# A change to a kernel

A Trainium2 kernel in raw Bass. Each change is traced through the code before it is run; then its result is given, and at the end why.

## The inputs

From the reference program:

~~~python
D_MODEL = 1024
BATCH = 1
SEQ = 256
DEPTH = 2
D_MIX = D_MODEL
D_RG = D_MIX // 2
RG_BLOCKS = 8
RG_BLOCK_W = D_RG // RG_BLOCKS
CONV_W = 4
RG_C = 8.0
GLA_HEADS = 4
GLA_VD = D_MIX - D_RG
GLA_KD = GLA_VD // 2
GLA_DK = GLA_KD // GLA_HEADS
GLA_DV = GLA_VD // GLA_HEADS
GLA_RANK = 16
GLA_TAU = 16.0
GLA_CHUNK = 64
D_IN = 2 * D_RG + 2 * GLA_KD + 2 * GLA_VD + GLA_RANK
D_FF = 2816
N_EXPERTS = 8
TOP_K = 2
N_DENSE = (DEPTH + 1) // 2
N_MOE = DEPTH // 2
EPS = 1e-6
DEPTH_2 = 1
GRID_W = 64
CTX_LEN = 256
HEAD_DIM = 64
A_HEADS = 4
R_HEADS = 4
R_DK = 64
R_DV = 128
A_QK = A_HEADS * 2 * HEAD_DIM
A_V = A_HEADS * 2 * HEAD_DIM
R_QK = R_HEADS * R_DK
R_V = R_HEADS * R_DV
D_IN_2 = 2 * A_QK + A_V + 2 * R_QK + 2 * R_V
D_MIX_2 = A_V + R_V
Q_BLOCK = 128
RET_CHUNK = 128
ROPE_BASE = 10000.0
N_EXPERTS_2 = 64
N_GROUPS = 8
TOPK_GROUPS = 4
TOP_K_2 = 8
D_EXPERT = D_MODEL // 4
D_SHARED = D_MODEL // 4
ROUTED_SCALE = 2.5
MOE_BLOCK = 128
NORM_EPS = 1e-6
_drawn_inputs = setup_inputs
def setup_inputs(seed=0):
    out = dict(first_inputs(seed))
    for name, value in second_inputs(seed + 1).items():
        if name != "x":
            out[name + "_2"] = value
    return out
def setup_inputs(seed=0):
    import zlib
    import numpy as np
    out = dict(_drawn_inputs(seed))
    spreads = {}
    factors = {'rg_ba': 31.975,
     'rg_bx': 6.36,
     'lambda_q2_2': 3.128,
     'lambda_k2_2': 8.0,
     'dattn_norm_g_2': 3.303,
     'ret_norm_g_2': 3.69}
    for name, (base, spread) in spreads.items():
        noise = np.random.default_rng([zlib.crc32(name.encode()), seed]).standard_normal(out[name].shape)
        drawn = base * np.exp(spread * noise) if base else spread * noise
        out[name] = __import__('jax').numpy.asarray(drawn.astype(out[name].dtype))
    for name, factor in factors.items():
        out[name] = (out[name] * factor).astype(out[name].dtype)
    return out
~~~

## The kernel

This version passes the check below. Parts that the changes do not touch are left out, as marked.

~~~python
from contextlib import ExitStack
import concourse.bass as bass
from concourse import mybir
F32 = mybir.dt.float32
U32 = mybir.dt.uint32
ALU = mybir.AluOpType
ACT = mybir.ActivationFunctionType
AX = mybir.AxisListType.X
P = 128
T = 256
TT = T // P
D = 1024
KD = D // P
CW = 256
RING = 9
U = RING // 3
LAYERS = 2
# ... lines 18 to 20 left out
FF = 2816
# ... lines 22 to 25 left out
E1, STEPS1, A1 = 8, FF // CW, 2 * T
E2, A2 = 64, 8 * T
# ... lines 28 to 31 left out
V_ADAB, V_G1, V_G2 = 0, 48, 56
# ... lines 33 to 70 left out
def build(nc, A, cst, rel, out):
    with ExitStack() as ctx:
        def sb(name, shape, dt=F32):
            return ctx.enter_context(nc.sbuf_tensor(name, shape, dt))
        sems = {}
        def sem(name):
            if name not in sems:
                sems[name] = ctx.enter_context(nc.semaphore(name))
            return sems[name]
        SLOT = KD * CW
        arena = sb("arena", [P, RING * SLOT + 11264 + 3 * 2048])
        TMP = arena[:, RING * SLOT:RING * SLOT + 11264]
        o3 = RING * SLOT + 11264
        mixf, Dretf, sqf = (arena[:, o3 + 2048 * n:o3 + 2048 * (n + 1)] for n in range(3))
        mixT = mixf.rearrange("p (k t) -> p k t", k=KD)
        Dret = Dretf.rearrange("p (h t) -> p h t", h=HEADS)
        sq = sqf.rearrange("p (k t) -> p k t", k=KD)
        xT = sb("xT", [P, KD, T])
        hcat = sb("hcat", [P, KD, 2 * T])
        hT = hcat[:, :, 0:T]
        hflat = hcat[:, :, :].rearrange("p k t -> p (k t)")
        C = sb("C", [P, C_N])
        VT = sb("VT", [P, 3, P])
        VN = sb("VN", [P, 3, P])
        rstd = sb("rstd", [P, T])
        ffn_s = sb("ffn_s", [P, 2, T])
        ffn_a = sb("ffn_a", [P, 2, T])
# ... lines 98 to 104 stand in the diff
        wx_bd = sb("wx_bd", [P, 4, P])
        wg2 = sb("wg2", [16, T])
        hn = sb("hn", [P, TT, D])
        rank_t = sb("rank_t", [P, TT, E2])
        meta = sb("meta", [P, 2, E2], mybir.dt.int32)
        ident = C[:, C_ID:C_ID + P]
        B = [ctx.enter_context(nc.psum_tensor(f"B{i}", [P, 512], F32)) for i in range(8)]
# ... lines 112 to 132 left out
        hT1 = hflat[:, 0:2048].rearrange("p (k t) -> p k t", k=KD)
# ... lines 134 to 167 left out
        PTs = ffn_g[:, 2:4, :]
        def cols(w, c0):
            return w.rearrange("(k p) f -> p k f", p=P)[:, :, c0:c0 + CW]
        WIN1 = [1024, 1280, 0, 256, 1536, 1792, 2048, 2304, 512, 768]
        WIN2 = [1536, 1792, 2048, 2304, 512, 768, 1024, 1280, 0, 256, 2560, 2816]
        stream, uses, last_in = [], [0] * RING, [None] * RING
        n_plain = [0]
        def add(what, release, slot=None):
            if slot is None:
                slot = (stream[-1]["slot"] + 1) % RING if stream else 0
            uses[slot] += 1
            stream.append(dict(what=what, release=release, slot=slot, use=uses[slot], before=last_in[slot]))
            last_in[slot] = len(stream) - 1
        def plain(w, c0):
# ... lines 182 to 187 stand in the diff
        def steps_of(ph, n, first_slot=None, wrap=None):
            mark(ph)
            for s in range(n):
                for part in range(3):
                    slot = None if wrap is None else (first_slot + 3 * wrap(s) + part) % (3 * 3 if ph == "f1" else 6)
# ... lines 193 to 202 stand in the diff
            mark(f"wout{l}")
# ... lines 204 to 221 stand in the diff
        def ffn_weights(ph, s):
            if ph == "f0":
                w1, w3, w2, c = A["ffn_w1"][0], A["ffn_w3"][0], A["ffn_w2"][0], s
            elif ph == "f1":
                e, c = s
                w1, w3, w2 = A["moe_w1"][0][e], A["moe_w3"][0][e], A["moe_w2"][0][e]
            elif ph == "sh":
                w1, w3, w2, c = A["shared_w1_2"][0], A["shared_w3_2"][0], A["shared_w2_2"][0], 0
            else:
                w1, w3, w2, c = A["exp_w1_2"][0][s], A["exp_w3_2"][0][s], A["exp_w2_2"][0][s], 0
            v1, v3 = (w.rearrange("(k p) f -> p k f", p=P) for w in (w1, w3))
            v2_ = w2.rearrange("(c k p) n -> c p k n", p=P, k=2)
            if isinstance(c, int):
                return v1[:, :, c * CW:(c + 1) * CW], v3[:, :, c * CW:(c + 1) * CW], v2_[c]
            return v1[:, :, bass.ts(c, CW)], v3[:, :, bass.ts(c, CW)], v2_[c]
        def slot_view(n):
            return arena[:, stream[n]["slot"] * SLOT:(stream[n]["slot"] + 1) * SLOT]
        def piece(n):
            return slot_view(n).rearrange("p (k f) -> p k f", k=KD)
        def piece_down(n):
            return slot_view(n).rearrange("p (k f) -> p k f", k=2)
        def arrived(eng, n, later=0):
# ... lines 244 to 249 stand in the diff
            def load(n):
                p = stream[n]
                if p["before"] is not None:
                    name, value = stream[p["before"]]["release"]
                    sp.wait_ge(sem(name), value)
                if isinstance(p["what"], tuple):
                    ph, s, part = p["what"]
                    dst = piece_down(n) if part == 2 else piece(n)
                    src = ffn_weights(ph, (s // STEPS1, s % STEPS1) if ph == "f1" else s)[part]
                else:
                    dst, src = piece(n), p["what"]
                sp.dma_start(dst, src).then_inc(piece_sem[p["slot"]], 16)
            def load_loop(ph, count, step):
                n0 = marks[ph][0]
                tiles = 2 * step(0, 0)[1]
                pieces = tiles // 2 * 3
                for n in range(n0, n0 + pieces):
                    load(n)
                with sp.Fori(1, count) as i:
                    for n in range(n0 + pieces, n0 + 2 * pieces):
                        name, value = stream[stream[n]["before"]]["release"]
                        sp.wait_ge(sem(name), i * tiles + (value - tiles))
                        part = (n - n0) % 3
# ... lines 273 to 287 stand in the diff
            sp.dma_start(out.rearrange("b (a p) d -> p (b a) d", p=P),
                         hflat[:, 0:2048].rearrange("p (a d) -> p a d", a=TT)).then_inc(sem("stored"), 16)
# ... lines 290 to 292 left out
        def _(pool):
            nc.gpsimd.memset(ones[:], 1.0).then_inc(sem("ones_ready"), 1)
# ... lines 295 to 299 left out
            for l in range(LAYERS):
                rows(l, V_ADAB, A["ada_b"][l].rearrange("(a p) -> a p", p=P))
                rows(l, V_G1, A["norm_mix_g"][l].rearrange("(a p) -> a p", p=P))
                rows(l, V_G2, A["norm_ffn_g"][l].rearrange("(a p) -> a p", p=P))
# ... lines 304 to 316 left out
            for k, name in enumerate(("ret_decay_fwd_2", "ret_decay_bwd_2")):
                pool.dma_start(small[:, 8 + 4 * k:12 + 4 * k],
                               A[name][0:1, :].to_broadcast([P, 4])).then_inc(sem("vec_in"), 16)
            for k, name in enumerate(("lambda_q1_2", "lambda_k1_2", "lambda_q2_2", "lambda_k2_2")):
                pool.dma_start(small[:, 256 + 64 * k:320 + 64 * k],
                               A[name][0:1, :].to_broadcast([P, 64])).then_inc(sem("vec_in"), 16)
            def layer_weights(l):
                s = sem("small_w_in")
                pool.dma_start(wf[:], A["w_in"][l].rearrange("(k p) f -> p k f", p=P)[:, :, 2560:2576]).then_inc(s, 16)
                pool.dma_start(wg2[:], A["gla_wg2"][l]).then_inc(s, 16)
                for bd, name in ((wa_bd, "rg_wa"), (wx_bd, "rg_wx")):
                    for half in range(2):
                        src = A[name][l].rearrange("(c b) d e -> b d c e", b=2)[half]
                        pool.dma_start(bd[64 * half:64 * half + 64, :, 64 * half:64 * half + 64],
                                       src).then_inc(s, 16)
            pool.wait_ge(sem("pool_zero"), 2)
            layer_weights(0)
            pool.dma_start(router[:, :, 0:8], A["router_w"][0].rearrange("(k p) f -> p k f", p=P)).then_inc(sem("router_in"), 16)
# ... lines 335 to 337 left out
            pool.dma_start(router[:], A["router_w_2"][0].rearrange("(k p) f -> p k f", p=P)).then_inc(sem("router_in"), 16)
            pool.dma_start(small[:, 192:256], A["router_bias_2"][0:1, :].to_broadcast([P, 64])).then_inc(sem("router_in"), 16)
# ... lines 340 to 347 left out
        def _(pe):
            mm = nc.tensor.matmul
            def transpose_in(src, half):
                for k in range(KD):
# ... lines 352 to 368 stand in the diff
                    last = mm(B[bank][:, 0:T], ones[:], sq[:, k, :], start=(k == 0), stop=(k == KD - 1))
                last.then_inc(sem("ss_ready"), 1)
            def project_T(n, bank, rhs, width=T):
                arrived(pe, n)
                w = piece(n)
                for m in range(2):
                    dst = B[bank[m]][:, 0:width] if width > T else B[bank][:, m * T:(m + 1) * T]
                    for k in range(KD):
                        last = mm(dst, w[:, k, m * P:(m + 1) * P], rhs[:, k, 0:width],
                                  start=(k == 0), stop=(k == KD - 1))
                last.then_inc(sem("plain_used"), 1)
            def project_nat(n, bank, lhs):
                arrived(pe, n)
                w = piece(n)
# ... lines 383 to 386 left out
                last.then_inc(sem("plain_used"), 1)
            def out_proj(name, banks, release):
                n0 = marks[name][0]
                for j in range(4):
# ... lines 391 to 398 left out
                    last.then_inc(sem("plain_used"), 1)
            def mixer1(l):
# ... lines 401 to 405 left out
                n0 = marks[f"win{l}"][0]
# ... lines 407 to 466 left out
                for b in range(2):
                    pe.wait_ge(sem("gla_sq_ready"), 2 * l + b + 1)
                    mm(B[b][:, :], ones[:], sqf[:, b * 512:(b + 1) * 512], start=True, stop=True).then_inc(sem("gla_ss_ready"), 1)
                pe.wait_ge(sem("mix_ready"), l + 1)
                out_proj(f"wout{l}", [4, 5, 6], lambda j: (sem("x_part"), 4 * l + 1))
# ... lines 472 to 493 left out
            def up_tile(n, m, rhs, width, later=None, bank=4):
                for part in range(2):
                    if m == 0:
                        arrived(pe, n + part, 0 if later is None else later(n + part))
                    w = piece(n + part)
                    for k in range(KD):
                        last = mm(B[bank + m][:, part * T:part * T + width], w[:, k, m * P:(m + 1) * P], rhs(k),
                                  start=(k == 0), stop=(k == KD - 1))
                last.then_inc(sem("h_ready"), 1)
            def down_tile(n, m, a_value, width, first, last_tile, later=None):
                pe.wait_ge(sem("a_ready"), a_value)
                if m == 0:
                    arrived(pe, n + 2, 0 if later is None else later(n + 2))
                w = piece_down(n + 2)
                for d in range(KD):
                    o = d * width
                    last = mm(B[o // 512][:, o % 512:o % 512 + width], w[:, m, d * P:(d + 1) * P],
# ... lines 511 to 527 stand in the diff
                    if width == 256 and half == 1:
                        pe.wait_ge(sem("heT_ready"), e * 2 + (2 * g0 + 1))
                    for kk in range(4):
                        k = 4 * half + kk
                        o = (half * 512 if width <= P else 0) + kk * width
                        for a in range(TT):
                            last = mm(B[6 + o // 512][:, o % 512:o % 512 + width], hn[:, a, k * P:(k + 1) * P],
                                      Pe[:, a, 0:width], start=(a == 0), stop=(a == 1))
                    last.then_inc(sem("he_psum"), 1)
            def experts1():
                n0, t0 = marks["f1"][0], base["f1"]
                pe.wait_ge(sem("outs_read"), 2)
                pe.wait_ge(sem("meta_ready"), 1)
                with pe.Fori(0, E1) as e:
                    c = load_meta(pe, 0, e, 1)
                    def expert(width):
                        gather(0, e, width)
                        hh = lambda k: heT[:, k * width:(k + 1) * width]
# ... lines 546 to 566 left out
            def experts2():
                n0, t0 = marks["f2"][0], base["f2"]
                def expert(e, j, i, last_one=False):
# ... lines 570 to 572 left out
                    def ups(width):
                        hh = lambda k: heT[:, k * width:(k + 1) * width]
                        pe.wait_ge(sem("heT_ready"), e * 2 + (2 * E1 + 2))
                        up_tile(n, 0, hh, width, later)
                        up_tile(n, 1, hh, width, later)
                    def downs(width):
                        pe.wait_ge(sem("outs_read"), e + (E1 + 5))
# ... lines 580 to 594 left out
            def combine_slots(b0, blocks, y, ws):
                def turn(b):
                    if b:
                        pe.wait_ge(sem("block_in"), 2 * (b0 + b))
                    else:
                        pe.wait_ge(sem("outs_read"), E1 + 2 if y is y1 else E1 + 5 + E2)
                        pe.wait_ge(sem("w_kept"), E1 if y is y1 else E1 + E2)
# ... lines 602 to 607 left out
                for b in range(blocks):
# ... lines 609 to 614 left out
                    last.then_inc(sem("block_done"), 1)
            def mixer2():
                n0 = marks["win2"][0]
# ... lines 618 to 620 left out
                for j in range(12):
# ... lines 622 to 626 left out
                    elif j == 1:
# ... lines 628 to 637 left out
                        last.then_inc(sem("plain_used"), 1)
# ... lines 639 to 645 left out
                for g in range(6):
                    if g >= 2:
                        pe.wait_ge(sem("rope_done"), g - 1)
                    for m in range(2):
                        src = [rq[:, m, :], rk[:, m, :], k2[:, m, T:], k2[:, 2 + m, T:], q2[:, m, :], q2[:, 2 + m, :]][g]
# ... lines 651 to 674 left out
                for b in range(2):
                    pe.wait_ge(sem("ret_sq"), b + 1)
                    mm(B[b][:, :], ones[:], sqf[:, b * 512:(b + 1) * 512], start=True, stop=True).then_inc(sem("ret_ss"), 1)
# ... lines 678 to 716 left out
            def att_out(h):
                pe.wait_ge(sem("aT_ready"), 2 * h + 2)
                for c in range(4):
                    vt = [2, 3, 0, 1][c]
                    last = mm(B[5 + h // 2][:, (h % 2) * T:(h % 2 + 1) * T], v2[:, vt, h * P:(h + 1) * P],
                              paT[:, h % 2, c, :], start=(c == 0), stop=(c == 3))
                last.then_inc(sem("att_o"), 1)
                if h % 2:
                    pe.wait_ge(sem("att_sq"), h // 2 + 1)
                    mm(B[7][:, :], ones[:], sqf[:, (h // 2) * 512:(h // 2 + 1) * 512], start=True, stop=True).then_inc(sem("att_ss"), 1)
# ... lines 727 to 734 left out
                transpose_in(XN[:, a * D:(a + 1) * D], a)
            pe.wait_ge(sem("c_act"), 1)
# ... lines 737 to 751 stand in the diff
                    experts1()
# ... lines 753 to 759 stand in the diff
            for a in range(TT):
                transpose_in(CN[:, a * D:(a + 1) * D], a)
            norm(6)
            mixer2()
            norm(7)
# ... lines 765 to 771 stand in the diff
            norm(8)
            pe.wait_ge(sem("h_norm"), 9)
            for a in range(TT):
                for k in range(KD):
                    last = nc.tensor.transpose(B[2 * a + k // 4][:, (k % 4) * P:(k % 4 + 1) * P],
# ... lines 777 to 783 stand in the diff
            fn = nc.scalar.activation
            count = [0]
            def link(ins):
                count[0] += 1
                ins.then_inc(sem("act_chain"), 1)
                act.wait_ge(sem("act_chain"), count[0])
            eps = small[:, 20:21]
            one = small[:, 21:22]
            def norm(n, src):
                if n >= 1:
                    act.wait_ge(sem("h_norm"), n)
                fn(sq[:, :, :], src, ACT.Square).then_inc(sem("sq_ready"), 1)
                act.wait_ge(sem("ss_ready"), n + 1)
                fn(rstd[:], B[6][:, 0:T], ACT.Sqrt, bias=eps, scale=1.0 / D).then_inc(sem("rms_ready"), 1)
# ... lines 798 to 805 stand in the diff
                    act.wait_ge(sem("hn_psum"), 2 * l + a + 1)
                    for half in range(2):
# ... lines 808 to 818 left out
            def keep_outputs(y, value, start, width):
                act.wait_ge(sem("down_done"), value)
# ... lines 821 to 825 left out
            def experts1():
                act.wait_ge(sem("meta_ready"), 1)
                t0 = base["f1"]
# ... lines 829 to 839 left out
            def experts2():
                act.wait_ge(sem("meta_ready"), 2)
                t0 = base["f2"]
# ... lines 843 to 858 left out
            def combine_slots(b0, blocks):
                for b in range(blocks):
                    act.wait_ge(sem("block_psum"), b0 + b + 1)
                    if b >= 2:
                        act.wait_ge(sem("block_done"), b0 + b - 1)
                    fn(Yn[:, b % 2, 0:512], B[4][:, :], ACT.Copy).then_inc(sem("block_in"), 1)
            def mixer1(l):
# ... lines 866 to 868 left out
                for j in range(10):
                    act.wait_ge(sem("plain_used"), W + j + 1)
# ... lines 871 to 885 left out
                    if j == 1:
                        act.wait_ge(sem("lf_ready"), l + 1)
                        for m in range(2):
                            fn(tmp1[:, m * T:(m + 1) * T], B[5][:, m * T:(m + 1) * T], ACT.Abs,
                               bias=VT[:, l, V_BG + m:V_BG + m + 1]).then_inc(sem("act_chain"), 1)
                        count[0] += 2
                        act.wait_ge(sem("act_chain"), count[0])
# ... lines 893 to 930 left out
            def mixer2():
                W = plain_at["win2"]
                for j in range(12):
                    act.wait_ge(sem("plain_used"), W + j + 1)
# ... lines 935 to 1000 left out
            act.dma_start(mixT[:, :, :].rearrange("p k t -> p (k t)"), rel).then_inc(sem("const_in"), 16)
            act.dma_start(XN.rearrange("p (a d) -> p a d", a=TT), A["x"].rearrange("b (a p) d -> p (b a) d", p=P)).then_inc(sem("x_in"), 16)
            act.wait_ge(sem("small_set"), 1)
# ... lines 1004 to 1007 left out
            fn(sview[:, 1, :], VT[:, 2, W_CC:W_CC + 8], ACT.Silu).then_inc(sem("c_act"), 1)
# ... lines 1009 to 1022 left out
            for h in range(HEADS):
                if h:
                    act.wait_ge(sem("D_ready"), h)
                for dr in range(2):
                    ins = fn(TMP[:, 4096 + dr * 512:4096 + (dr + 1) * 512], mixT[:, 2 * dr:2 * dr + 2, :].rearrange("p k t -> p (k t)"), ACT.Exp,
                             scale=small[:, 72 + 4 * dr + h:73 + 4 * dr + h])
                ins.then_inc(sem("Dexp_ready"), 1)
            for l in range(LAYERS):
                if l:
                    act.wait_ge(sem("x_ready"), 1)
                    norm(2, xT[:, :, :])
                mixer1(l)
# ... lines 1035 to 1041 stand in the diff
                    act.wait_ge(sem("top_diff"), 1)
                    fn(small[:, 400:402], small[:, 402:404], ACT.Exp).then_inc(sem("top_exp"), 1)
                    experts1()
                    combine_slots(0, A1 // P)
            act.wait_ge(sem("x_ready"), 2)
            norm(4, xT[:, :, :])
            act.wait_ge(sem("x_ready"), 3)
            act.dma_start(CN.rearrange("p (a d) -> p a d", a=TT), A["ctx_2"].rearrange("b (a p) d -> p (b a) d", p=P)).then_inc(sem("ctx_in"), 16)
            norm(5, xT[:, :, :])
            ctxT = mixT
# ... lines 1052 to 1058 left out
            norm(6, ctxT[:, :, :])
            act.wait_ge(sem("h_norm"), 7)
            mixer2()
            act.wait_ge(sem("x_part"), 12)
            norm(7, xT[:, :, :])
# ... lines 1064 to 1070 stand in the diff
            norm(8, xT[:, :, :])
            act.wait_ge(sem("stored"), 16)
        @block.vector
        def _(dve):
            V = nc.vector
            count = [0]
            def link(ins):
                count[0] += 1
                ins.then_inc(sem("dve_chain"), 1)
                dve.wait_ge(sem("dve_chain"), count[0])
# ... lines 1081 to 1085 left out
            def scale_cols(row, l, v, sc_at, dst):
                link(V.tensor_scalar(dst, modc[:, v, sc_at:sc_at + 8], 1.0, None, ALU.add))
                link(V.tensor_tensor(dst, dst, VT[:, l, row:row + 8], ALU.mult))
            def norm(n, src, dst, gain, shift=None):
                dve.wait_ge(sem("rms_ready"), n + 1)
                recip(rstd[:])
                link(V.tensor_tensor(sq[:, :, :], src, rstd[:].unsqueeze(1).to_broadcast([P, KD, T]), ALU.mult))
                for k in range(KD):
                    if shift is None:
                        ins = V.tensor_scalar(dst(k), sq[:, k, :], gain[:, k:k + 1], None, ALU.mult)
# ... lines 1096 to 1115 stand in the diff
                        dve.wait_ge(sem("he_psum"), 2 * (e + g0))
                else:
# ... lines 1118 to 1128 left out
            def experts1():
                t0 = base["f1"]
                def tiles(e):
# ... lines 1132 to 1143 left out
            def experts2():
                t0 = base["f2"]
                def tiles(e):
# ... lines 1147 to 1157 left out
            def combine_slots(b0, blocks):
                for b in range(blocks):
                    dve.wait_ge(sem("block_psum"), b0 + b + 1)
                    if b >= 2:
                        dve.wait_ge(sem("block_done"), b0 + b - 1)
                    V.tensor_copy(Yn[:, b % 2, 512:1024], B[5][:, :])
                    V.tensor_copy(PTs[:, b % 2, :], B[6][:, 0:T]).then_inc(sem("block_in"), 1)
            def places(l, E):
                for a in range(TT):
                    link(V.tensor_tensor_scan(mskx[:, a, 0:E], C[:, C_UP:C_UP + 1].to_broadcast([P, E]), msk[:, a, 0:E], 0.0,
                                              ALU.mult, ALU.add))
# ... lines 1169 to 1174 left out
                for a in range(TT):
                    link(V.scalar_tensor_tensor(out=rank[:, a, 0:E], in0=B[7][:, (2 + a) * E:(3 + a) * E], scalar=1.0,
# ... lines 1177 to 1198 stand in the diff
                link(V.memset(upad[:, :, 0:3], 0.0))
                link(V.memset(sT[:, :, :], 0.0))
                dve.wait_ge(sem("lsig_ready"), l + 1)
                for m in range(2):
                    link(V.tensor_scalar(d1[:, m * T:(m + 1) * T], B[5][:, m * T:(m + 1) * T],
                                         VT[:, l, V_BG + m:V_BG + m + 1], 0.0, ALU.add, ALU.min))
                done(V.tensor_tensor(d1, d1, tmp1, ALU.subtract), "lf_done", l + 1)
                for m in range(2):
                    link(V.tensor_tensor_scan(lfs[:, m * T:(m + 1) * T], C[:, C_SCAN:C_SCAN + T], d1[:, m * T:(m + 1) * T],
                                              0.0, ALU.mult, ALU.add))
# ... lines 1209 to 1249 left out
                for n in range(NCH - 1):
                    src = B[5 + n % 2][:, (n // 2) * T:(n // 2 + 1) * T].rearrange("p (a v) -> p a v", a=2)
                    if n == 0:
                        ins = V.tensor_copy(St[:, 0, :, :], src)
                    else:
                        for pr in range(2):
                            ins = V.scalar_tensor_tensor(out=St[:, n, pr, :], in0=St[:, n - 1, pr, :],
                                                         scalar=small[:, 128 + pr * 4 + n:129 + pr * 4 + n],
                                                         in1=src[:, pr, :], op0=ALU.mult, op1=ALU.add)
                    done(ins, "state_ready", 3 * l + n + 1)
                for b in range(2):
# ... lines 1261 to 1264 left out
                    link(V.scalar_tensor_tensor(out=g2, in0=g2, scalar=VT[:, l, V_GLAG:V_GLAG + 1],
                                                in1=sc_sig[:, s].rearrange("p (h t) -> p h t", h=2), op0=ALU.mult, op1=ALU.mult))
# ... lines 1267 to 1273 stand in the diff
                dve.wait_ge(sem("sp_exp"), 1)
                link(V.tensor_scalar(s2, y, 2.0, None, ALU.add))
# ... lines 1276 to 1279 left out
                for n in (15, 13, 11, 9, 7, 5, 3):
                    link(V.scalar_tensor_tensor(out=p, in0=p, scalar=1.0 / n, in1=s2, op0=ALU.add, op1=ALU.mult))
                link(V.scalar_tensor_tensor(out=p, in0=p, scalar=1.0, in1=s, op0=ALU.add, op1=ALU.mult))
                link(V.tensor_scalar(y, x, -1.0, 0.0, ALU.mult, ALU.max))
                link(V.scalar_tensor_tensor(out=p, in0=p, scalar=2.0, in1=y, op0=ALU.mult, op1=ALU.add))
# ... lines 1285 to 1361 left out
            def mixer2():
# ... lines 1363 to 1390 left out
                for b in range(2):
# ... lines 1392 to 1395 left out
                    link(V.scalar_tensor_tensor(out=r2, in0=r2, scalar=VT[:, 2, W_RG:W_RG + 1],
                                                in1=hflat[:, s].rearrange("p (h t) -> p h t", h=2), op0=ALU.mult, op1=ALU.mult))
                    done(V.tensor_tensor(mixT[:, 4:8, :].rearrange("p (h r) t -> p r h t", r=2)[:, b],
# ... lines 1399 to 1401 left out
                for g in range(8):
# ... lines 1403 to 1407 left out
                        combine(g - 1)
                    if g == 6:
# ... lines 1410 to 1416 stand in the diff
                link(V.reciprocal(rs, small[:, 160 + 2 * g:162 + 2 * g]))
                link(V.tensor_tensor(rs[:, 1:2], rs[:, 1:2], small[:, 188:189], ALU.mult))
# ... lines 1419 to 1421 left out
            def att_norm(b):
# ... lines 1423 to 1425 left out
                ins = V.scalar_tensor_tensor(out=mixT[:, 2 * b:2 * b + 2, :].rearrange("p k t -> p (k t)"), in0=B[5 + b][:, :],
# ... lines 1427 to 1434 left out
            link(V.tensor_copy(VT[:, 0:2, 0:V_ROWS], B[6][:, 0:2 * P].rearrange("p (l r) -> p l r", l=2)[:, :, 0:V_ROWS]))
            done(V.tensor_copy(VT[:, 2, 0:W_ROWS], B[6][:, 2 * P:2 * P + W_ROWS]), "vec_done", 1)
            link(V.tensor_copy(small[:, 0:4], VT[:, 0, V_LAM:V_LAM + 4]))
            link(V.tensor_copy(small[:, 4:8], VT[:, 1, V_LAM:V_LAM + 4]))
            V.tensor_copy(small[:, 22:23], small[:, 20:21]).then_inc(sem("small_set"), 1)
            dve.wait_ge(sem("vec_in"), NVEC)
            for k in range(2):
# ... lines 1442 to 1444 left out
                link(V.tensor_reduce(small[:, 184 + k:185 + k], v, AX, ALU.add))
            V.tensor_copy(small[:, 22:23], small[:, 20:21]).then_inc(sem("lam_dot"), 1)
            softplus()
            dve.wait_ge(sem("lam_exp"), 1)
            link(V.tensor_tensor(small[:, 188:189], small[:, 186:187], small[:, 187:188], ALU.subtract))
# ... lines 1450 to 1489 stand in the diff
                for half in range(2):
                    ins = V.tensor_copy(hflat[:, a * D + half * 512:a * D + (half + 1) * 512], B[2 * a + half][:, :])
                ins.then_inc(sem("out_tile"), 1)
_INS = [
    "x", "c", "ada_w", "ada_b", "norm_mix_g", "norm_ffn_g", "w_in", "rg_conv_w", "rg_conv_b", "rg_wa", "rg_ba", "rg_wx",
    "rg_bx", "rg_lambda", "gla_wg2", "gla_bg", "gla_norm_g", "w_out", "ffn_w1", "ffn_w3", "ffn_w2", "router_w",
    "moe_w1", "moe_w3", "moe_w2", "final_g", "c_2", "ctx_2", "c_ctx_2", "ada_w_2", "ada_b_2", "norm1_g_2", "w_in_2",
# ... lines 1497 to 1500 left out
def kernel(**inputs):
# ... lines 1502 to 1506 left out
    arrays, A = {}, {}
    for name in _INS:
# ... lines 1509 to 1512 left out
        A[name] = nc.dram_tensor(f"in_{name}", a.shape, F32, kind="ExternalInput").ap()
# ... lines 1514 to 1522 left out
~~~

## The check

Each version is built for the chip and then run in the instruction-level simulator with its race detector on. The run must end, and the outputs must be finite and agree with the reference within bounds. A version can fail by a data race, a semaphore race, a deadlock, NaN or inf, wrong values, a read of memory that it has not written, or a refusal by the build. The simulator fills memory that was never written with NaN and refuses most reads of bytes that still belong to an earlier tile. The race detector takes semaphore waits and drains, with what follows from them, as order. Queue order serves between TensorE's matmuls and transposes, except in the row-tile case below; on another engine it does not order a compute instruction's write after an earlier compute instruction's read, whatever the distance. It also counts as data races, when nothing orders them, two engines on one PSUM bank and 32-partition quadrant, reads included; two matmuls from different row tiles of one tiling mode into one bank and quadrant; and two Pool instructions in which different Q7 cores both read or both write the same 16 partitions, the cores being counted from each operand's start partition. A wait on an engine's compute instruction covers its earlier compute instructions. Most reads of SBUF or PSUM bytes last written under another tensor's name are refused, padding included.

## Change 1, to the kernel above

~~~diff
--- before.py
+++ after.py
@@ -98,7 +98,7 @@
         ffn_g = sb("ffn_g", [P, 4, T])
         ones = sb("ones", [P, P])
         small = sb("small", [P, 640])
-        modc = sb("modc", [P, 2, 48])
+        modc = sb("modc", [P, 4, 48])
         router = sb("router", [P, KD, 64])
         wf = sb("wf", [P, KD, 16])
         wa_bd = sb("wa_bd", [P, 4, P])
@@ -182,6 +182,24 @@
             n_plain[0] += 1
             add(cols(w, c0), ("plain_used", n_plain[0]))
         marks, base, tile0 = {}, {}, [0]
+        ADA_UNITS = 24 // 2
+        units = [("ada0", u) for u in range(ADA_UNITS)]
+        for u in range(ADA_UNITS):
+            units += [("ada1", u), ("ada2", 2 * u), ("ada2", 2 * u + 1)]
+        unit_pieces, n_ada = [], [0]
+        F0_STEPS = FF // CW
+        F0_UNITS = ADA_UNITS + 24
+        def add_unit():
+            name, u = units[len(unit_pieces)]
+            w = A["ada_w_2"][0] if name == "ada2" else A["ada_w"][int(name[-1])]
+            js = (u,) if name == "ada2" else (2 * u, 2 * u + 1)
+            unit_pieces.append([len(stream) + i for i in range(len(js))])
+            for j in js:
+                n_ada[0] += 1
+                add(cols(w, j * CW), ("ada_used", n_ada[0]))
+        def units_after(f):
+            upto = lambda f: min(F0_UNITS, (f * F0_UNITS + 20) // 21)
+            return range(ADA_UNITS + upto(f), ADA_UNITS + upto(f + 1))
         def mark(name):
             marks[name] = (len(stream), n_plain[0])
             base[name] = tile0[0]
@@ -193,10 +211,10 @@
                     name = "down_done" if part == 2 else "h_ready"
                     add((ph, s, part), (name, tile0[0] + 2 * s + 2), slot)
             tile0[0] += 2 * n
+        for u in range(ADA_UNITS):
+            add_unit()
+        step_at = {}
         for l in range(LAYERS):
-            mark(f"ada{l}")
-            for j in range(24):
-                plain(A["ada_w"][l], j * CW)
             mark(f"win{l}")
             for c0 in WIN1:
                 plain(A["w_in"][l], c0)
@@ -204,18 +222,26 @@
             for j in range(4):
                 plain(A["w_out"][l], j * CW)
             if l == 0:
-                steps_of("f0", 11)
+                mark("f0")
+                step_at["f0"] = []
+                for st in range(F0_STEPS):
+                    step_at["f0"].append(len(stream))
+                    for part in range(3):
+                        add(("f0", st, part), ("down_done" if part == 2 else "h_ready", 2 * st + 2))
+                    for f in (2 * st, 2 * st + 1):
+                        for _ in units_after(f):
+                            add_unit()
+                    assert len(stream) - step_at["f0"][-1] + 2 <= RING + 2
+                tile0[0] += 2 * F0_STEPS
             else:
                 steps_of("f1", E1 * STEPS1, 0, lambda s: s % STEPS1 % 3)
-        mark("ada2")
-        for j in range(24):
-            plain(A["ada_w_2"][0], j * CW)
         mark("win2")
         for c0 in WIN2:
             plain(A["w_in_2"][0], c0)
         mark("wout2")
         for j in range(4):
             plain(A["w_out_2"][0], j * CW)
+        step_at["sh"] = [len(stream)]
         steps_of("sh", 1, 0, lambda s: 0)
         steps_of("f2", E2, 3, lambda s: s % 2)
         piece_sem = [sem(f"piece_in_{i}") for i in range(RING)]
@@ -244,6 +270,8 @@
             eng.wait_ge(piece_sem[stream[n]["slot"]], (later + stream[n]["use"]) * 16)
         def uses_per_expert(n):
             return 4 if stream[n]["slot"] < 6 else 3
+        def unit_pieces_before(n):
+            return sum(len(p) for p in unit_pieces[:n])
         block = ctx.enter_context(nc.Block())
         @block.sync
         def _(sp):
@@ -273,15 +301,10 @@
                         dst = piece_down(n) if part == 2 else piece(n)
                         sp.dma_start(dst, ffn_weights(ph, step(i, (n - n0 - pieces) // 3)[0])[part])\
                           .then_inc(piece_sem[stream[n]["slot"]], 16)
-            for l in range(LAYERS):
-                for n in range(marks[f"ada{l}"][0], marks[f"f{l}"][0]):
-                    load(n)
-                if l == 0:
-                    for n in range(marks["f0"][0], marks["ada1"][0]):
-                        load(n)
-                else:
-                    load_loop("f1", E1, lambda i, s: ((i, s), STEPS1))
-            for n in range(marks["ada2"][0], marks["f2"][0]):
+            for n in range(marks["f1"][0]):
+                load(n)
+            load_loop("f1", E1, lambda i, s: ((i, s), STEPS1))
+            for n in range(marks["win2"][0], marks["f2"][0]):
                 load(n)
             load_loop("f2", E2 // 2, lambda i, s: (i * 2 + s, 2))
             sp.wait_ge(sem("out_tile"), 2)
@@ -352,17 +375,15 @@
                     last = nc.tensor.transpose(B[2 * half + k // 4][:, (k % 4) * P:(k % 4 + 1) * P],
                                                src[:, k * P:(k + 1) * P], ident)
                 last.then_inc(sem("xin_ready"), 1)
-            def ada(name, nv):
-                n0 = marks[name][0]
-                for j in range(24):
-                    arrived(pe, n0 + j)
-                    w = piece(n0 + j)
-                    for m in (2 * j, 2 * j + 1):
-                        for k in range(KD):
-                            last = mm(B[7][:, nv * m:nv * m + nv], w[:, k, (m % 2) * P:(m % 2 + 1) * P],
-                                      small[:, 32 + 2 * k:32 + 2 * k + nv] if nv == 2 else small[:, 24 + k:25 + k],
-                                      start=(k == 0), stop=(k == KD - 1))
-                    last.then_inc(sem("plain_used"), 1)
+            def ada_unit(n):
+                name, u = units[n]
+                pe.wait_ge(sem("ada_used"), unit_pieces_before(n + 1))
+                for i in range(2):
+                    for m in range(2):
+                        o = 64 + 48 * i + 2 * u + m if name == "ada2" else 2 * (2 * u + i) + m
+                        last = mm(B[7][:, o:o + 1], ffn_g[:, 2 * (n % 2) + i, m * P:(m + 1) * P], ones[:, 0:1],
+                                  start=True, stop=True)
+                last.then_inc(sem("ada_psum"), 1)
             def norm(n, bank=6):
                 pe.wait_ge(sem("sq_ready"), n + 1)
                 for k in range(KD):
@@ -511,17 +532,21 @@
                               ffn_a[:, m, 0:width], start=(first and o % 512 == 0), stop=last_tile,
                               skip_group_check=True)
                 last.then_inc(sem("down_done"), 1)
-            def dense(ph, steps):
-                n0, t0 = marks[ph][0], base[ph]
+            def dense(ph):
+                starts, t0 = step_at[ph], base[ph]
+                tiles = 2 * len(starts)
                 hh = lambda k: hT1[:, k, :]
-                up_tile(n0, 0, hh, T)
-                for s in range(steps):
-                    n = n0 + 3 * s
-                    up_tile(n, 1, hh, T)
-                    down_tile(n, 0, t0 + 2 * s + 1, T, s == 0, False)
-                    if s + 1 < steps:
-                        up_tile(n + 3, 0, hh, T)
-                    down_tile(n, 1, t0 + 2 * s + 2, T, False, s + 1 == steps)
+                up_tile(starts[0], 0, hh, T)
+                for f in range(tiles):
+                    if f + 1 < tiles:
+                        up_tile(starts[(f + 1) // 2], (f + 1) % 2, hh, T)
+                    if ph == "f0" and f >= 1:
+                        for n in units_after(f - 1):
+                            ada_unit(n)
+                    down_tile(starts[f // 2], f % 2, t0 + f + 1, T, f == 0, f + 1 == tiles)
+                if ph == "f0":
+                    for n in units_after(tiles - 1):
+                        ada_unit(n)
             def gather(g0, e, width):
                 pe.wait_ge(sem("Pe_ready"), e + (g0 + 1))
                 for half in range(2):
@@ -737,15 +762,16 @@
             pe.wait_ge(sem("ones_ready"), 1)
             pe.wait_ge(sem("vec_done"), 1)
             norm(0)
+            for n in range(ADA_UNITS):
+                ada_unit(n)
             for l in range(LAYERS):
-                ada(f"ada{l}", 1)
                 if l:
                     norm(2)
                 mixer1(l)
                 norm(2 * l + 1)
                 pe.wait_ge(sem("h_norm"), 2 * l + 2)
                 if l == 0:
-                    dense("f0", 11)
+                    dense("f0")
                 else:
                     route(0, E1)
                     places(0, E1)
@@ -753,7 +779,6 @@
                     combine_slots(0, A1 // P, y1, w1s)
                 pe.wait_ge(sem("x_ready"), l + 1)
             norm(4)
-            ada("ada2", 2)
             norm(5)
             pe.wait_ge(sem("ctx_in"), 16)
             pe.wait_ge(sem("ctx_go"), 1)
@@ -765,7 +790,7 @@
             pe.wait_ge(sem("h_norm"), 8)
             route(1, E2)
             pe.wait_ge(sem("outs_read"), E1 + 4)
-            dense("sh", 1)
+            dense("sh")
             places(1, E2)
             experts2()
             combine_slots(A1 // P, A2 // P, y2, w2s)
@@ -777,7 +802,7 @@
                                                xT[:, k, a * P:(a + 1) * P], ident)
                 last.then_inc(sem("outT_ready"), 1)
         plain_at = {}
-        for name in ("ada0", "win0", "wout0", "ada1", "win1", "wout1", "ada2", "win2", "wout2"):
+        for name in ("win0", "wout0", "win1", "wout1", "win2", "wout2"):
             plain_at[name] = marks[name][1]
         @block.scalar
         def _(act):
@@ -798,8 +823,8 @@
             def silu(m, value, width):
                 act.wait_ge(sem("h_ready"), value)
                 fn(ffn_s[:, m, 0:width], B[4 + m][:, 0:width], ACT.Silu).then_inc(sem("s_ready"), 1)
-            def dense(ph, steps):
-                for f in range(2 * steps):
+            def dense(ph):
+                for f in range(2 * len(step_at[ph])):
                     silu(f % 2, base[ph] + f + 1, T)
             def rows_of_h(l):
                 for a in range(TT):
@@ -1035,7 +1060,7 @@
                 act.wait_ge(sem("x_part"), 4 * l + 4)
                 norm(2 * l + 1, xT[:, :, :])
                 if l == 0:
-                    dense("f0", 11)
+                    dense("f0")
                 else:
                     act.wait_ge(sem("h_norm"), 4)
                     rows_of_h(0)
@@ -1064,7 +1089,7 @@
             act.wait_ge(sem("logits_ready"), 2)
             fn(RT[:, 0:128], B[7][:, 0:128], ACT.Sigmoid).then_inc(sem("top_exp"), 1)
             rows_of_h(1)
-            dense("sh", 1)
+            dense("sh")
             experts2()
             combine_slots(A1 // P, A2 // P)
             act.wait_ge(sem("x_ready"), 4)
@@ -1096,20 +1121,47 @@
                     else:
                         ins = V.tensor_scalar(dst(k), sq[:, k, :], gain[:, k:k + 1], shift[:, k:k + 1], ALU.mult, ALU.add)
                 done(ins, "h_norm", n + 1)
-            def ada(name, l, nv):
-                dve.wait_ge(sem("plain_used"), plain_at[name] + 24)
-                src = B[7][:, 0:48 * nv].rearrange("p (m v) -> p v m", v=nv)
-                for v in range(nv):
-                    link(V.tensor_tensor(modc[:, v, :], src[:, v, :], VT[:, l, V_ADAB:V_ADAB + 48], ALU.add))
+            def ada_unit(n):
+                name, _ = units[n]
+                pieces = unit_pieces[n]
+                written = [0, 0]
+                for p in pieces:
+                    arrived(dve, p)
+                if n >= 2:
+                    dve.wait_ge(sem("ada_psum"), n - 1)
+                for k in range(KD):
+                    for i in range(2):
+                        acc = ffn_g[:, 2 * (n % 2) + i, :]
+                        w = piece(pieces[i % len(pieces)])[:, k, :]
+                        c = small[:, 32 + 2 * k + i:33 + 2 * k + i] if name == "ada2" else small[:, 24 + k:25 + k]
+                        if k == 0:
+                            ins = V.tensor_scalar(acc, w, c, None, ALU.mult)
+                        else:
+                            dve.wait_ge(sem("dve_chain"), written[i])
+                            ins = V.scalar_tensor_tensor(out=acc, in0=w, scalar=c, in1=acc, op0=ALU.mult, op1=ALU.add)
+                        if k == KD - 1 and (len(pieces) == 2 or i == 1):
+                            ins.then_inc(sem("ada_used"), 1)
+                        else:
+                            ins.then_inc(sem("dve_chain"), 1)
+                            count[0] += 1
+                            written[i] = count[0]
+            def modulation(v, nv, col, units_done):
+                dve.wait_ge(sem("ada_psum"), units_done)
+                for i in range(nv):
+                    link(V.tensor_tensor(modc[:, v + i, :], B[7][:, col + 48 * i:col + 48 * (i + 1)],
+                                         VT[:, v if v < 2 else 2, V_ADAB:V_ADAB + 48], ALU.add))
             gcol = small[:, 376:384]
             gcol_f = small[:, 384:392]
             def product(m, value, width):
                 dve.wait_ge(sem("s_ready"), value)
                 V.tensor_tensor(ffn_a[:, m, 0:width], ffn_s[:, m, 0:width], B[4 + m][:, T:T + width],
                                 ALU.mult).then_inc(sem("a_ready"), 1)
-            def dense(ph, steps):
-                for f in range(2 * steps):
+            def dense(ph):
+                for f in range(2 * len(step_at[ph])):
                     product(f % 2, base[ph] + f + 1, T)
+                    if ph == "f0":
+                        for n in units_after(f):
+                            ada_unit(n)
             def matrices(g0, e, ws, start):
                 if isinstance(e, int):
                     if e > 0 or g0 > 0:
@@ -1177,22 +1229,22 @@
                                                 in1=msk[:, a, 0:E], op0=ALU.add, op1=ALU.mult))
                     ins = V.tensor_scalar(rank[:, a, 0:E], rank[:, a, 0:E], -1.0, None, ALU.add)
                     link(ins) if a == 0 else done(ins, "meta_ready", l + 1)
-            def add_ffn(name, value, nth):
+            def add_ffn(name, value, nth, v):
                 dve.wait_ge(sem(name), value)
                 for d in range(KD):
                     ins = V.scalar_tensor_tensor(out=xT[:, d, :], in0=B[d // 2][:, (d % 2) * T:(d % 2 + 1) * T],
-                                                 scalar=modc[:, 0, 40 + d:41 + d], in1=xT[:, d, :], op0=ALU.mult, op1=ALU.add)
+                                                 scalar=modc[:, v, 40 + d:41 + d], in1=xT[:, d, :], op0=ALU.mult, op1=ALU.add)
                 if nth:
                     done(ins, "x_ready", nth)
                 else:
                     ins.then_inc(sem("outs_read"), 1)
-            def add_mix(name, nth, banks):
+            def add_mix(name, nth, banks, v):
                 for j in range(4):
                     dve.wait_ge(sem("plain_used"), plain_at[name] + j + 1)
                     for m in range(2):
                         d = 2 * j + m
                         ins = V.scalar_tensor_tensor(out=xT[:, d, :], in0=B[banks[j % len(banks)]][:, m * T:(m + 1) * T],
-                                                     scalar=modc[:, 0, 16 + d:17 + d], in1=xT[:, d, :], op0=ALU.mult, op1=ALU.add)
+                                                     scalar=modc[:, v, 16 + d:17 + d], in1=xT[:, d, :], op0=ALU.mult, op1=ALU.add)
                     ins.then_inc(sem("x_part"), 1)
                 dve.wait_ge(sem("x_part"), 4 * nth + 4)
             def mixer1(l):
@@ -1267,7 +1319,7 @@
                     ins = V.tensor_tensor(mixT[:, 4:8, :].rearrange("p (h r) t -> p r h t", r=2)[:, b],
                                           B[2 + b][:, :].rearrange("p (h t) -> p h t", h=2), g2, ALU.mult)
                 done(ins, "mix_ready", l + 1)
-                add_mix(f"wout{l}", l, [4, 5, 6])
+                add_mix(f"wout{l}", l, [4, 5, 6], l)
             def softplus():
                 x, y, s, s2, p = (small[:, 0:16], small[:, 384:400], small[:, 400:416], small[:, 416:432],
                                   small[:, 432:448])
@@ -1410,7 +1462,7 @@
                         att_norm(0)
                 combine(7)
                 att_norm(1)
-                add_mix("wout2", 2, [0, 1, 2, 3])
+                add_mix("wout2", 2, [0, 1, 2, 3], 2)
             def combine(g):
                 dve.wait_ge(sem("p_ready"), 2 * g + 2)
                 rs = small[:, 176:178]
@@ -1450,40 +1502,44 @@
             link(V.tensor_scalar(small[:, 188:189], small[:, 188:189], LAM_INIT, None, ALU.add))
             link(V.tensor_scalar(small[:, 189:190], VT[:, 2, W_DG:W_DG + 1], 1.0 - LAM_INIT, None, ALU.mult))
             decays()
+            dve.wait_ge(sem("c_act"), 1)
+            for n in range(ADA_UNITS):
+                ada_unit(n)
+            modulation(0, 1, 0, ADA_UNITS)
             for l in range(LAYERS):
-                ada(f"ada{l}", l, 1)
-                scale_cols(V_G1, l, 0, 8, gcol)
-                scale_cols(V_G2, l, 0, 32, gcol_f)
-                norm(2 * l, xT[:, :, :], lambda k: hT1[:, k, :], gcol, modc[:, 0, 0:8])
+                scale_cols(V_G1, l, l, 8, gcol)
+                scale_cols(V_G2, l, l, 32, gcol_f)
+                norm(2 * l, xT[:, :, :], lambda k: hT1[:, k, :], gcol, modc[:, l, 0:8])
                 mixer1(l)
-                norm(2 * l + 1, xT[:, :, :], lambda k: hT1[:, k, :], gcol_f, modc[:, 0, 24:32])
+                norm(2 * l + 1, xT[:, :, :], lambda k: hT1[:, k, :], gcol_f, modc[:, l, 24:32])
                 if l == 0:
-                    dense("f0", 11)
-                    add_ffn("down_done", base["f0"] + 22, 1)
+                    dense("f0")
+                    add_ffn("down_done", base["f0"] + 22, 1, 0)
+                    modulation(1, 1, 0, ADA_UNITS + F0_UNITS)
+                    modulation(2, 2, 64, ADA_UNITS + F0_UNITS)
                 else:
                     top2_gates()
                     places(0, E1)
                     experts1()
                     combine_slots(0, A1 // P)
-                    add_ffn("block_done", A1 // P, 2)
+                    add_ffn("block_done", A1 // P, 2, 1)
             norm(4, xT[:, :, :], lambda k: xT[:, k, :], VT[:, 1, V_EXTRA:V_EXTRA + 8])
             V.tensor_copy(small[:, 22:23], small[:, 20:21]).then_inc(sem("x_ready"), 1)
-            ada("ada2", 2, 2)
-            scale_cols(V_G1, 2, 0, 8, gcol)
-            norm(5, xT[:, :, :], lambda k: hcat[:, k, 0:T], gcol, modc[:, 0, 0:8])
+            scale_cols(V_G1, 2, 2, 8, gcol)
+            norm(5, xT[:, :, :], lambda k: hcat[:, k, 0:T], gcol, modc[:, 2, 0:8])
             V.tensor_copy(small[:, 22:23], small[:, 20:21]).then_inc(sem("ctx_go"), 1)
-            scale_cols(V_G1, 2, 1, 8, gcol)
-            norm(6, mixT[:, :, :], lambda k: hcat[:, k, T:2 * T], gcol, modc[:, 1, 0:8])
-            scale_cols(V_G2, 2, 0, 32, gcol_f)
+            scale_cols(V_G1, 2, 3, 8, gcol)
+            norm(6, mixT[:, :, :], lambda k: hcat[:, k, T:2 * T], gcol, modc[:, 3, 0:8])
+            scale_cols(V_G2, 2, 2, 32, gcol_f)
             mixer2()
-            norm(7, xT[:, :, :], lambda k: hT1[:, k, :], gcol_f, modc[:, 0, 24:32])
+            norm(7, xT[:, :, :], lambda k: hT1[:, k, :], gcol_f, modc[:, 2, 24:32])
             group_gates()
-            dense("sh", 1)
-            add_ffn("down_done", base["sh"] + 2, 0)
+            dense("sh")
+            add_ffn("down_done", base["sh"] + 2, 0, 2)
             places(1, E2)
             experts2()
             combine_slots(A1 // P, A2 // P)
-            add_ffn("block_done", (A1 + A2) // P, 4)
+            add_ffn("block_done", (A1 + A2) // P, 4, 2)
             norm(8, xT[:, :, :], lambda k: xT[:, k, :], VT[:, 2, W_FG:W_FG + 8])
             for a in range(TT):
                 dve.wait_ge(sem("outT_ready"), a + 1)
~~~

### Trace

1. The hunks in order.
- `modc` goes from [P,2,48] to [P,4,48], 384 bytes more per partition.
- New unit list, `add_unit` and `units_after`; new release semaphore `ada_used`.
- Stream: 24 ada0 pieces first, then ada1 and ada2 pieces woven into f0. The blocks marked ada0/1/2 go; `step_at` is new.
- SP loads everything before f1 in one run, then f1, then win2 up to f2.
- PE `ada_unit`: one-column matmuls of `ffn_g` against `ones` into `B[7]`, then `ada_psum`.
- PE `dense` is rewritten over f, its tiles in the same order, with units in it. ACT `dense` only changes its count.
- DVE `ada_unit` (accumulators in `ffn_g`), `modulation`, and `v` indices into `modc`.

2. Unit counts. `upto(f)` for f=0..22 gives 0,2,4,6,7,9,11,12,14,16,18,19,21,23,24,26,28,30,31,33,35,36,36. `F0_UNITS` is 12+24=36, so every unit is placed and at most 2 follow one tile. In steps 0..10 the unit pieces number 6,4,5,4,5,4,4,6,4,5,1, total 48 = 24+24. The assertion allows 3+6=9 per step and holds at its edge in steps 0 and 7.

3. `ada_used`. A two-piece unit increments at k=7 for i=0 and again for i=1; a one-piece unit increments only at i=1. `n_ada` numbers pieces in the same order, and PE waits for `unit_pieces_before(n + 1)`: 2 for unit 0, 24 for unit 11, 26 for unit 12, 27 for unit 13, 72 for unit 47. In a one-piece unit the final i=0 write goes to `dve_chain`, but it precedes the i=1 instruction that PE waits on, and a wait covers earlier ones of that engine. Slot release is equally safe: both readers of the piece are finished at that count.

4. DVE accumulation. Is the read of `acc` after its write ordered? `dve.wait_ge(sem("dve_chain"), written[i])` precedes each k≥1. From count c: k=0 gives c+1 and c+2; k=1,i=0 waits c+1, k=1,i=1 waits c+2, and so on up to k=7. The Trainium skill warns (VectorE page, the DRAIN section) that the pipeline flush does not make a same-engine read-after-write safe, so these waits are needed, and they are there. Increments going to `ada_used` are not counted in `count[0]`, so later `link` calls still name reachable values.

5. Reuse of `ffn_g`. Unit n writes half n%2, last read by PE in unit n-2. The wait `ada_psum >= n-1` is exactly that unit's increment: unit 2 waits 1, unit 12 waits 11, unit 47 waits 46. `PTs` aliases rows 2:4, but `combine_slots` writes it only after `modulation` has waited for `ada_psum` 48. Other aliases of `ffn_g` would be in omitted lines; no printed line touches it in f0.

6. Can SP, PE and DVE lock in f0? f0 opens at stream index 38. PE at trip f runs up(f+1), units_after(f-1), down(f); DVE runs product(f), units_after(f).
- Trip 0: up(0), up(1) and down(0) use the three pieces of step 0.
- Trip 1: up(2) uses s0+9 and s0+10, whose slots held s0 and s0+1, released at `h_ready` 2 by up(1). Units 12 and 13 use s0+3..s0+5. Piece s0+11 needs `down_done` 2, which is down(1) in this same trip, and its first use is down(2) in trip 2.
- DVE unit 14, after product(1), needs `ada_psum` 13, PE's unit 12 in trip 1. That unit stands after up(2), which does not need DVE unit 14.
- Middle, st to st+1: up needs pieces through start(st+1)+1, hence releases only through start(st)+1 when a step has at most 9 pieces. Those are up(2st+1), down(2st-1) and units through units_after(2st-1), all of earlier trips. Unit pieces of step st+1 need releases at most through start(st+1)-1, which down(2st+1) and units_after(2st+1) give.
- Steps 7 and 0, with 9 pieces, meet the bound exactly: start(8)+1-9 = start(7)+1.
- With at most 2 units per tile, unit n-2 always belongs to an earlier tile. No cycle.
- Last: unit 47 is in units_after(20), PE runs it in trip 21 before down(21); units_after(21) is empty.

7. Banks of the rewritten dense. up(f+1) rewrites `B[4]` or `B[5]`, last read by product(f-1). down(f-1) has waited `a_ready` t0+f before up(f+1) is issued, and that product followed ACT's silu through `s_ready`. product(f+2) overwrites `ffn_a[m]` only after up(f+2), issued after down(f), and TensorE matmuls complete in order. The sequence for "sh" is up, up, down, down, with first/last flags at f=0 and f=1. Closed.

8. `B[7]`. f0 downs fill banks 0 to 3, ups 4 and 5, norm 6. Single-column groups with start=True clear bits but not data, as the Trainium skill states for PSUM `first_mm`, and nothing that these units write in bank 7 accumulates across instructions. Columns: ada0/ada1 0..47, ada2 64..111 and 112..159, disjoint, all written before `modulation`. `modulation(1, ...)` and `(2, ...)` wait 48 = every unit. Might layer 1's mixer write bank 7 during these reads? `x_ready` comes before the reads, but `h_norm` 3 comes after them. PE's wait at the head of `mixer1` is in omitted lines; its operand `hT1` is made by that norm, and the printed PE work before it is norm(2), bank 6.

9. Values. acc[p,f] = sum over k of w[k*128+p,f]*c[k*128+p]; the matmul with `ones[:, 0:1]` sums p into partition f. For a two-piece unit the column is 2j+m with j=2u+i, matching `modc` order. ada2 uses `small` column 32+2k+i, vector i, giving rows 2 and 3; norm 6 takes row 3, and the rest of the second model takes row 2. VT row choice is 0, 1, 2, 2. The c columns are covered by `c_act` before the first unit. PE waits `ones_ready`.

10. Other streams. f1 still begins at slot 0 and ends at slot 5, so win2 begins at 6 and wout2 takes 0..3. sh uses 0..2 and the first f2 steps 3..5 and 0..2; each load waits on `before`, whose value follows the new list. `uses_per_expert` counts within f1, whose slots are unchanged. `plain_at` matches the marks that remain. DVE now waits on `piece_sem` directly, and the next DMA into that slot needs `ada_used`, so no later increment can satisfy the wait early.

11. Removed `ada` calls also held waits. Without `ada("ada2")`, `scale_cols` writes `gcol` straight after norm(4); its last reader, norm(2), was followed by many chain waits. The two tensor_copy writes of `small[:, 22:23]` are separated by linked instructions.

12. Weighing. Nothing printed fails. The riskiest access is DVE's rewrite of `ffn_g` while PE reads it, closed by `dve.wait_ge(sem("ada_psum"), n - 1)`; next is the ring in the 9-piece steps, closed by the assertion and step 6. Remaining doubt lies in omitted mixer lines and aliases. The forecast is a pass.

Verdict before the run: it passes the check (chance of passing: 87 in 100).

### Result

The version passed the check.

## Why change 1 passed

A near version failed with a data race:

~~~text
RaceCondition: Single-core race (core 0)
READ(ffn_g) without proper synchronization with prior op WRITE(ffn_g) which is DVE instruction #68, but this READ is only synchronized with DVE instructions through #67.
[cut]
~~~

From that version to this one:

~~~diff
--- before.py
+++ after.py
@@ -184,6 +184,7 @@
         marks, base, tile0 = {}, {}, [0]
         ADA_UNITS = 24 // 2
-        units = [("ada0", u) for u in range(ADA_UNITS)] + [("ada1", u) for u in range(ADA_UNITS)] + \
-                [("ada2", u) for u in range(24)]
+        units = [("ada0", u) for u in range(ADA_UNITS)]
+        for u in range(ADA_UNITS):
+            units += [("ada1", u), ("ada2", 2 * u), ("ada2", 2 * u + 1)]
         unit_pieces, n_ada = [], [0]
         F0_STEPS = FF // CW
@@ -231,4 +232,5 @@
                         for _ in units_after(f):
                             add_unit()
+                    assert len(stream) - step_at["f0"][-1] + 2 <= RING + 2
                 tile0[0] += 2 * F0_STEPS
             else:
@@ -1123,4 +1125,5 @@
                 name, _ = units[n]
                 pieces = unit_pieces[n]
+                written = [0, 0]
                 for p in pieces:
                     arrived(dve, p)
@@ -1135,5 +1138,5 @@
                             ins = V.tensor_scalar(acc, w, c, None, ALU.mult)
                         else:
-                            dve.wait_ge(sem("dve_chain"), count[0] - 1)
+                            dve.wait_ge(sem("dve_chain"), written[i])
                             ins = V.scalar_tensor_tensor(out=acc, in0=w, scalar=c, in1=acc, op0=ALU.mult, op1=ALU.add)
                         if k == KD - 1 and (len(pieces) == 2 or i == 1):
@@ -1142,4 +1145,5 @@
                             ins.then_inc(sem("dve_chain"), 1)
                             count[0] += 1
+                            written[i] = count[0]
             def modulation(v, nv, col, units_done):
                 dve.wait_ge(sem("ada_psum"), units_done)
~~~

`ada_unit` on DVE interleaves two running sums in `ffn_g`; each step reads the `acc` written two instructions earlier. The easiest place to break is k=7, i=1 of a two-piece unit. With `count[0]` at c on entry, k=0 to 6 raise it to c+14. The k=7, i=0 write increments `ada_used` instead, so the count stays c+14. The i=1 read needs the k=6, i=1 write, number c+14. `dve.wait_ge(sem("dve_chain"), written[i])` waits for exactly that.

The near version waited `count[0] - 1`, here c+13, which covers only k=6, i=0. Its message fits: the write is #68, the read is ordered through #67. The pair is likely k=6, i=1 and k=7, i=1. In a one-piece unit the k=7, i=0 write still counts, so the old formula gave c+14.

The deciding rule, that DVE order alone does not cover read after write, comes from the message and the Trainium skill's VectorE page. That page also reports that one intervening DVE op removed the stale read, so harm on a chip is unclear.

The near version's order also put four two-piece units in step 0: 11 pieces. `up_tile` of step 1 would need a slot released by `down_done` 2, which PE issues later. That hang is not run; the interleaved order gives 9.

The trace in hindsight. The forecast was right. Step 4 decided it: it found that each accumulation waits on its own `written[i]` and that `ada_used` increments are left out of `count[0]`. It did not write out k=7, where the wait is c+14 and the near version's would be c+13. Step 6, with the counts of step 2, closes the ring risk. Step 12 ranked the `ffn_g` rewrite against PE as riskiest, while the near version broke on DVE's own read. Step 5 on other aliases of `ffn_g` and step 8 on the head of `mixer1` rested on left-out lines; the pass settles both for the simulator.

To carry over. When interleaved DVE accumulations send some increments to another semaphore, work out the wait of the last iteration for each accumulator: a fixed offset from a shared count slips once one instruction is not counted. When work is woven into a slot ring, also recount the pieces between a slot's release and its next use.
